# Plain fp32 products for a few contraction tiles of both projections, and the adaLN gate vector staged in four pieces

A Trainium2 kernel in Tile, reviewed for correctness before it was run.

## The reference

~~~python
import jax, jax.numpy as jnp
from jax import lax
import numpy as np
D_MODEL = 4096
BATCH = 1
SEQ = 256
DEPTH = 1
HEAD_DIM = 128
D_MIX = D_MODEL
W_A = D_MIX // 2
W_B = D_MIX - W_A
N_GROUPS_A = W_A // HEAD_DIM
N_GROUPS_B = W_B // HEAD_DIM
CONV_A = 3
CONV_B = 31
D_IN = 4 * W_A + 3 * W_B
SPLITS = (W_A, 2 * W_A, 3 * W_A, 4 * W_A, 4 * W_A + W_B, 4 * W_A + 2 * W_B)
EPS = 1e-6
kernel_name = "hymba_style_conv_hybrid_adaln"
def _rmsnorm(x, g):
    xf = x.astype(jnp.float32)
    y = xf * lax.rsqrt(jnp.mean(xf * xf, axis=-1, keepdims=True) + EPS)
    return (y * g.astype(jnp.float32)).astype(x.dtype)
def _layernorm(x, g, b):
    xf = x.astype(jnp.float32)
    mu = jnp.mean(xf, axis=-1, keepdims=True)
    xc = xf - mu
    var = jnp.mean(xc * xc, axis=-1, keepdims=True)
    y = xc * lax.rsqrt(var + EPS) * g.astype(jnp.float32) + b.astype(jnp.float32)
    return y.astype(x.dtype)
def _causal_depthwise_conv(u, w):
    k, ch = w.shape
    return lax.conv_general_dilated(
        u, w[:, None, :].astype(u.dtype),
        window_strides=(1,), padding=((k - 1, 0),),
        dimension_numbers=("NWC", "WIO", "NWC"),
        feature_group_count=ch)
def setup_inputs(seed: int = 0) -> dict:
    key = jax.random.key(seed)
    ks = jax.random.split(key, 14)
    f32 = jnp.float32
    x = jax.random.normal(ks[0], (BATCH, SEQ, D_MODEL), f32)
    c = jax.random.normal(ks[1], (BATCH, D_MODEL), f32)
    norm_g = 1.0 + 0.01 * jax.random.normal(ks[2], (DEPTH, D_MODEL), f32)
    w_ada = 0.5 * D_MODEL ** -0.5 * jax.random.normal(ks[3], (DEPTH, D_MODEL, 3 * D_MODEL), f32)
    b_ada = 0.01 * jax.random.normal(ks[4], (DEPTH, 3 * D_MODEL), f32)
    w_in = D_MODEL ** -0.5 * jax.random.normal(ks[5], (DEPTH, D_MODEL, D_IN), f32)
    conv_a_w = CONV_A ** -0.5 * jax.random.normal(ks[6], (DEPTH, CONV_A, W_A), f32)
    conv_b_w = CONV_B ** -0.5 * jax.random.normal(ks[7], (DEPTH, CONV_B, W_B), f32)
    conv_b_b = 0.01 * jax.random.normal(ks[8], (DEPTH, W_B), f32)
    ln_b_g = 1.0 + 0.01 * jax.random.normal(ks[9], (DEPTH, W_B), f32)
    ln_b_b = 0.01 * jax.random.normal(ks[10], (DEPTH, W_B), f32)
    w_out = D_MIX ** -0.5 * jax.random.normal(ks[11], (DEPTH, D_MIX, D_MODEL), f32)
    final_g = 1.0 + 0.01 * jax.random.normal(ks[12], (D_MODEL,), f32)
    return {"x": x, "c": c, "norm_g": norm_g, "w_ada": w_ada, "b_ada": b_ada,
            "w_in": w_in, "conv_a_w": conv_a_w, "conv_b_w": conv_b_w,
            "conv_b_b": conv_b_b, "ln_b_g": ln_b_g, "ln_b_b": ln_b_b,
            "w_out": w_out, "final_g": final_g}
def reference(x, c, norm_g, w_ada, b_ada, w_in, conv_a_w, conv_b_w, conv_b_b,
              ln_b_g, ln_b_b, w_out, final_g):
    c_act = jax.nn.silu(c)
    for l in range(DEPTH):
        mod = c_act @ w_ada[l] + b_ada[l]
        shift, scale, gate = jnp.split(mod, 3, axis=-1)
        h = _rmsnorm(x, norm_g[l]) * (1.0 + scale[:, None, :]) + shift[:, None, :]
        proj = jnp.einsum("bsd,de->bse", h, w_in[l])
        a_b, a_c, a_x, a_z, b_v, b_g, b_z = jnp.split(proj, SPLITS, axis=-1)
        y_a = a_b * _causal_depthwise_conv(a_c * a_x, conv_a_w[l]) * jax.nn.silu(a_z)
        u = b_v * jax.nn.sigmoid(b_g)
        u = _causal_depthwise_conv(u, conv_b_w[l]) + conv_b_b[l]
        y_b = jax.nn.silu(_layernorm(u, ln_b_g[l], ln_b_b[l])) * jax.nn.silu(b_z)
        y = jnp.concatenate([y_a, y_b], axis=-1)
        x = x + gate[:, None, :] * jnp.einsum("bse,ed->bsd", y, w_out[l])
    return _rmsnorm(x, final_g)
_first_inputs = setup_inputs
def setup_inputs(seed=0):
    import zlib
    import numpy as np
    out = dict(_first_inputs(seed))
    spreads = {}
    factors = {}
    for name, (base, spread) in spreads.items():
        noise = np.random.default_rng([zlib.crc32(name.encode()), seed]).standard_normal(out[name].shape)
        drawn = base * np.exp(spread * noise) if base else spread * noise
        out[name] = __import__('jax').numpy.asarray(drawn.astype(out[name].dtype))
    for name, factor in factors.items():
        out[name] = (out[name] * factor).astype(out[name].dtype)
    return out
_narrow_inputs = setup_inputs
def setup_inputs(seed=0):
    out = dict(_narrow_inputs(seed))
    wider = {'norm_g': 12.0,
     'b_ada': 7.54,
     'conv_b_b': 12.0,
     'ln_b_g': 12.0,
     'ln_b_b': 12.0,
     'final_g': 6.48}
    for name, times in wider.items():
        mean = out[name].mean()
        out[name] = (mean + times * (out[name] - mean)).astype(out[name].dtype)
    return out
_drawn_inputs = setup_inputs
def setup_inputs(seed=0):
    import zlib
    import numpy as np
    out = dict(_drawn_inputs(seed))
    spreads = {}
    factors = {'conv_b_b': 2.865, 'ln_b_g': 4.431, 'ln_b_b': 5.396}
    for name, (base, spread) in spreads.items():
        noise = np.random.default_rng([zlib.crc32(name.encode()), seed]).standard_normal(out[name].shape)
        drawn = base * np.exp(spread * noise) if base else spread * noise
        out[name] = __import__('jax').numpy.asarray(drawn.astype(out[name].dtype))
    for name, factor in factors.items():
        out[name] = (out[name] * factor).astype(out[name].dtype)
    return out
~~~

## The kernel before

This version passed the check below.

~~~python
import itertools
from contextlib import ExitStack
import numpy as np
import concourse.bacc as bacc
import concourse.bass as bass
import concourse.tile as tile
from concourse import mybir
from concourse._compat import with_exitstack
from concourse.bass_utils import run_bass_kernel_spmd
from concourse.masks import make_identity
F32 = mybir.dt.float32
F32R = mybir.dt.float32r
AF = mybir.ActivationFunctionType
ALU = mybir.AluOpType
P = 128
D = 4096
S = 256
NS = S // P
KT = D // P
CT = 512
NE = 7 * 2048 // CT
NDT = D // CT
NB = 16
TAPS = 31
EPS = 1e-6
BLOCKS = (2, 4, 4, 4, 6, 6, 6)
ALONE = 15
EARLY = {1: 14}
KD = 2
AHEAD = 2
ROW = 2048
FILL = 40
HOLD = 5
UNIT = 1.363
FIRST = 29.0
RATE = 0.375
W_LOAD = 0.2622
ADA_LOAD = 1.0486
LOW_PART = 0.57
ADA_SUM = 2.42
SLACK = 3.0
H_LEAD = (10, 6, 5, 4, 3)
H_DUE = 10
A_STEP = 4
CONV_END = 74
NORM_AT = 76
NORM_STEP = 2
LOAD_AT = 2
TILE_STEP = 3
O_BADA = 0
O_G = O_BADA + 64
O_CAW = O_G + 32
O_CBW = O_CAW + 48
O_CBB = O_CBW + NB * TAPS
O_LNG = O_CBB + NB
O_LNB = O_LNG + NB
O_BGATE = O_LNB + NB
PK = O_BGATE + KT
def _segments():
    order = [20, 16, 21, 17, 22, 18, 23, 19]
    order += [e + i for i in range(4) for e in (4, 8, 12, 0)]
    order += [24, 25, 26, 27]
    segs, done = [], dict.fromkeys(order, 0)
    for b in range(len(BLOCKS)):
        for n, e in enumerate(order if (len(BLOCKS) - 1 - b) % 2 == 0 else order[::-1]):
            k0, k1 = done[e], sum(BLOCKS[:b + 1]) - (KD if n < EARLY.get(b, 0) else 0)
            if b == 0 and n < ALONE:
                k1 = 1
            done[e] = k1
            if n == 0 and b:
                segs[-1][0], segs[-1][3] = b, k1
            else:
                segs.append([b, e, k0, k1])
    return segs
def _steps(k0, k1):
    cuts = [k0] + [k for k in range(k0 + 1, k1) if k % KD == 0] + [k1]
    return [(a, b - a) for a, b in zip(cuts, cuts[1:])]
SEGS = _segments()
FIRST_USE = {}
_t = 0
for _, _, _k0, _k1 in SEGS:
    for _k, _n in _steps(_k0, _k1):
        for _i in range(_n):
            FIRST_USE.setdefault(_k + _i, _t)
        _t += _n
@with_exitstack
def decoder_block(ctx: ExitStack, tc: tile.TileContext, x, c, w_mod, w_gate, w_in, w_out, xt, pk, final_g, out):
    nc = tc.nc
    first = ctx.enter_context(tc.tile_pool(name="first", bufs=1))
    pks = first.tile([P, PK], F32, name="pks")
    first.tile([P, 16], F32, name="filler")
    split = ctx.enter_context(tc.tile_pool(name="split", bufs=3))
    const = ctx.enter_context(tc.tile_pool(name="const", bufs=1))
    const.tile([P, FILL], F32, name="fill")
    big = ctx.enter_context(tc.tile_pool(name="big", bufs=34))
    cbc = ctx.enter_context(tc.tile_pool(name="cbc", bufs=1))
    raws = ctx.enter_context(tc.tile_pool(name="raws", bufs=4))
    rows = ctx.enter_context(tc.tile_pool(name="rows", bufs=3))
    dram = ctx.enter_context(tc.tile_pool(name="dram", bufs=1, space=bass.MemoryType.DRAM))
    pmm = ctx.enter_context(tc.tile_pool(name="pmm", bufs=3, space=bass.MemoryType.PSUM))
    pms = ctx.enter_context(tc.tile_pool(name="pms", bufs=2, space=bass.MemoryType.PSUM))
    def bigt(name, shape=(P, 2, 512), dtype=F32):
        return big.tile(list(shape), dtype, tag="a", name=name)
    def misc(name, shape=(P, 512)):
        return pms.tile(list(shape), F32, tag="m", name=name)
    def pst(name):
        return pmm.tile([P, NS, CT], F32, tag="ps", name=name)
    nc.scalar.dma_start(pks, pk)
    ident = const.tile([P, P], F32, name="ident")
    make_identity(nc, ident)
    ones = const.tile([P, P], F32, name="ones")
    nc.gpsimd.memset(ones, 1.0)
    mean_w = const.tile([P, P], F32, name="mean_w")
    nc.gpsimd.memset(mean_w, 1.0 / (NB * P))
    dummy = const.tile([P, 1], F32, name="dummy")
    caw = pks[:, O_CAW:O_CAW + 48].rearrange("p (t k) -> p t k", k=3)
    cbw = pks[:, O_CBW:O_CBW + NB * TAPS].rearrange("p (t k) -> p t k", k=TAPS)
    xv = x[0].rearrange("(s p) d -> p s d", p=P)
    ov = out[0].rearrange("(s p) d -> p s d", p=P)
    def table(func):
        nc.scalar.activation(out=dummy, in_=ones[:, 0:1], func=func)
    def rsqrt_steps(y, v, t):
        def root():
            nc.scalar.activation(out=t, in_=v, func=AF.Sqrt)
        def rest():
            nc.vector.reciprocal(out=y, in_=t)
            nc.vector.tensor_tensor(out=t, in0=y, in1=y, op=ALU.mult)
            nc.vector.tensor_tensor(out=t, in0=t, in1=v, op=ALU.mult)
            nc.vector.tensor_scalar(out=t, in0=t, scalar1=-0.5, scalar2=1.5, op0=ALU.mult, op1=ALU.add)
            nc.vector.tensor_tensor(out=y, in0=y, in1=t, op=ALU.mult)
        return root, rest
    plan = [(w_in[e], k, n) for _, e, k0, k1 in SEGS for k, n in _steps(k0, k1)]
    end_in = sum(n for _, _, n in plan)
    start_last = sum(k1 - k0 for b, _, k0, k1 in SEGS if b < len(BLOCKS) - 1)
    conv_end = end_in + CONV_END
    plan += [(w_out[dt], k0 + k, KD) for k0 in (0, KT // 2) for dt in range(NDT) for k in range(0, KT // 2, KD)]
    loaded = []
    step = 0
    now = 0
    queue = []
    filler = []
    vec = load = 0.0
    def put(t, f, cost=0.0):
        queue.append((t, cost, f))
        queue.sort(key=lambda e: e[0])
    def spread(work, start, end, cost=0.0):
        for i, f in enumerate(work):
            put(start + i * (end - start) / len(work), f, cost)
    def run_due():
        nonlocal vec, load
        t = FIRST + UNIT * now
        while queue and queue[0][0] <= now:
            _, cost, f = queue.pop(0)
            vec = max(vec, t - SLACK) + cost
            f()
        while filler:
            due, mb, cost, f = filler[0]
            if due > now and (max(vec, t - SLACK) + cost > t + UNIT * KD or max(load, t - SLACK) + mb / RATE > t + UNIT):
                break
            filler.pop(0)
            vec = max(vec, t - SLACK) + cost
            load = max(load, t - SLACK) + mb / RATE
            f()
    def load_w(i):
        nonlocal vec, load
        src, k, n = plan[i]
        raw = raws.tile([P, KD, CT], F32, tag="r", name=f"w{i}_r")
        part = slice(k % KD, k % KD + n)
        nc.sync.dma_start(raw[:, part], src[k // KD][:, part])
        if 0 <= i - len(plan) + KT // 2 // KD < HOLD:
            hi, lo = (bigt(f"w{i}_{t}", (P, KD, CT), F32R) for t in "hl")
        else:
            hi, lo = (split.tile([P, KD, CT], F32R, tag=t, name=f"w{i}_{t}") for t in "hl")
        nc.scalar.copy(hi[:, part], raw[:, part])
        nc.vector.tensor_tensor(out=lo[:, part], in0=raw[:, part], in1=hi[:, part].bitcast(F32), op=ALU.subtract)
        t = FIRST + UNIT * now
        vec = max(vec, t - SLACK) + LOW_PART * n
        load = max(load, t - SLACK) + W_LOAD * n / RATE
        return hi, lo
    def next_w():
        while len(loaded) <= min(step + AHEAD, len(plan) - 1):
            loaded.append(load_w(len(loaded)))
        return loaded[step]
    def advance():
        nonlocal step, now
        now += plan[step][2]
        step += 1
    def products(ps, act, parts, k0, n, first, last, tokens=range(NS), seeded=False):
        hi, lo = parts
        for k in range(k0, k0 + n):
            f, l = first and k == k0, last and k == k0 + n - 1
            for s in tokens:
                out = ps[s] if isinstance(ps, list) else ps[:, s]
                ah, al = (act[k][:, h, s * P:(s + 1) * P] for h in range(2))
                i = k % KD
                nc.tensor.matmul(out, ah, hi[:, i], start=f, stop=False, skip_group_check=seeded)
                nc.tensor.matmul(out, ah, lo[:, i], start=False, stop=False, skip_group_check=seeded)
                nc.tensor.matmul(out, al, hi[:, i], start=False, stop=l, skip_group_check=seeded)
    def hi_part(dst, src):
        nc.scalar.copy(dst[:, :, 0], src)
    def lo_part(dst, src):
        nc.vector.tensor_tensor(out=dst[:, :, 1], in0=src, in1=dst[:, :, 0].bitcast(F32), op=ALU.subtract)
    modT = const.tile([P, 64], F32, name="modT")
    gscT = const.tile([P, KT], F32, name="gscT")
    gateT = const.tile([P, KT], F32, name="gateT")
    pts = const.tile([P, 4], F32, name="pts")
    part_no = itertools.count()
    cB = cbc.tile([P, D], F32, name="cB")
    def ada_steps(name, srcs, bias, dst):
        at = next(part_no) % 4
        pt = pts[:, at:at + 1]
        def piece(q):
            raw = rows.tile([P, ROW], F32, tag="r", name=f"{name}_{q}")
            nc.sync.dma_start(raw, srcs[q])
            nc.vector.tensor_tensor_reduce(out=raw, in0=raw, in1=cB[:, q * ROW:(q + 1) * ROW], scale=1.0, scalar=pt if q else bias, op0=ALU.mult, op1=ALU.add, accum_out=dst if q else pt)
        return [lambda q=q: piece(q) for q in range(D // ROW)]
    def mod_steps(k):
        def scale(f):
            f()
            nc.vector.scalar_tensor_tensor(out=gscT[:, k:k + 1], in0=modT[:, 32 + k:33 + k], scalar=1.0, in1=pks[:, O_G + k:O_G + k + 1], op0=ALU.add, op1=ALU.mult)
        work = []
        for t in (1, 0):
            col = 32 * t + k
            work += ada_steps(f"mod{k}_{t}", w_mod[k, t], pks[:, O_BADA + col:O_BADA + col + 1], modT[:, col:col + 1])
        work[1] = lambda f=work[1]: scale(f)
        return work
    gate_d = dram.tile([D], F32, name="gate_d")
    gate = {}
    def gate_steps():
        return [f for k in range(KT) for f in ada_steps(f"gate{k}", w_gate[k], pks[:, O_BGATE + k:O_BGATE + k + 1], gateT[:, k:k + 1])]
    def gate_store():
        ps = misc("gate_ps", (P, P))
        row = bigt("gate_row", (P, P))
        def turn():
            nc.tensor.transpose(ps[:KT], gateT, ident)
        def store():
            nc.scalar.copy(row[:KT], ps[:KT])
            nc.scalar.dma_start(gate_d.rearrange("(k p) -> k p", p=P), row[:KT])
        turn()
        put(now + 2 * KD, store)
    act_h = {}
    def h_steps(ks):
        st = {}
        n = len(ks)
        def fetch():
            st["x"] = bigt(f"xc{ks[0]}", (P, n, S))
            nc.sync.dma_start(st["x"], xt[:, ks[0]:ks[0] + n])
        def by_token():
            nc.vector.tensor_tensor(out=st["x"], in0=st["x"], in1=rstd.unsqueeze(1).broadcast_to([P, n, S]), op=ALU.mult)
        def by_channel():
            for i, k in enumerate(ks):
                nc.scalar.activation(out=st["x"][:, i], in_=st["x"][:, i], func=AF.Identity, scale=gscT[:, k:k + 1], bias=modT[:, k:k + 1])
        def high():
            st["h"] = bigt(f"hT{ks[0]}", (P, n, 2, S), F32R)
            hi_part(st["h"], st["x"])
        def low():
            lo_part(st["h"], st["x"])
            for i, k in enumerate(ks):
                act_h[k] = st["h"][:, i]
        return [(fetch, 0.0), (by_token, 0.3 * n + 0.05), (by_channel, 0.0), (high, 0.0), (low, 0.3 * n + 0.05)]
    crow = [bigt(f"crow{q}", (P, 1024)) for q in range(4)]
    for q in range(4):
        nc.sync.dma_start(crow[q][:1], c[:, q * 1024:(q + 1) * 1024])
    xn = []
    for q in range(4):
        for s in range(NS):
            t = bigt(f"xn{q}_{s}", (P, 1024))
            nc.sync.dma_start(t, xv[:, s, q * 1024:(q + 1) * 1024])
            xn.append(t)
    sums = const.tile([P, NS, 8], F32, name="sums")
    table(AF.Silu)
    def row_squares(i):
        total = sums[:, i % 2, i // 2:i // 2 + 1]
        if i % 2 == 0:
            nc.scalar.activation(out=xn[i], in_=xn[i], func=AF.Square, accum_out=total)
        else:
            nc.vector.tensor_tensor_reduce(out=xn[i], in0=xn[i], in1=xn[i], scale=1.0, scalar=0.0, op0=ALU.mult, op1=ALU.add, accum_out=total)
    row_squares(0)
    for q in range(4):
        ps = pst(f"cps{q}")
        for h in range(2):
            nc.tensor.matmul(ps[:, h], ones[:1], crow[q][:1, h * CT:(h + 1) * CT], start=True, stop=True)
        nc.scalar.activation(out=cB[:, q * 1024:(q + 1) * 1024], in_=ps, func=AF.Silu)
        for i in ((1, 2, 3), (4, 5), (6, 7), ())[q]:
            row_squares(i)
    table(AF.Sqrt)
    tiny = const.tile([P, 3, NS], F32, name="tiny")
    v, y, t = (tiny[:, i] for i in range(3))
    root, rest = rsqrt_steps(y, v, t)
    first_mod = mod_steps(0)
    first_h = h_steps([0])
    nc.vector.tensor_reduce(out=v, in_=sums[:, :, :4], axis=mybir.AxisListType.X, op=ALU.add)
    nc.vector.tensor_scalar(out=v, in0=v, scalar1=1.0 / D, scalar2=EPS, op0=ALU.mult, op1=ALU.add)
    root()
    first_mod[0]()
    rest()
    yb = bigt("yb", (P, NS, P))
    for s in range(NS):
        nc.vector.tensor_scalar(out=yb[:, s], in0=ones, scalar1=y[:, s:s + 1], scalar2=None, op0=ALU.mult)
    rstd = const.tile([P, S], F32, name="rstd")
    ps = misc("rstd_ps", (P, S))
    for s in range(NS):
        nc.tensor.matmul(ps[:, s * P:(s + 1) * P], yb[:, s], ident, start=True, stop=True)
    nc.scalar.copy(rstd, ps)
    table(AF.Silu)
    first_h[0][0]()
    first_mod[1]()
    first_h[1][0]()
    first_mod[2]()
    first_mod[3]()
    loaded.append(load_w(0))
    for f, _ in first_h[2:]:
        f()
    vec = load = FIRST - SLACK
    work = [f for k in range(1, KT) for f in mod_steps(k)]
    gates_due = end_in + KT // 2 * NDT - 20
    need = [(FIRST_USE[k] - H_DUE, len(work) * k // (KT - 1)) for k in range(1, KT)]
    work += gate_steps()
    need.append((gates_due, len(work)))
    hull = [(-3.0, 0)]
    while hull[-1][1] < len(work):
        t0, n0 = hull[-1]
        hull.append(max((p for p in need if p[1] > n0), key=lambda p: ((p[1] - n0) / max(p[0] - t0, 0.1), p[0])))
    for n, f in enumerate(work):
        filler.append((float(np.interp(n + 1, [d for _, d in hull], [t for t, _ in hull])), ADA_LOAD, ADA_SUM, f))
    put(gates_due + 4, gate_store)
    for ks in [[1]] + [[k, k + 1] for k in range(KD, KT, KD)]:
        for (f, cost), lead in zip(h_steps(ks), H_LEAD):
            put(FIRST_USE[ks[0]] - lead, f, cost)
    yT = {}
    def split_y(j, src):
        t = bigt(f"yT{j}", (P, 2, 2, S), F32R)
        for i in range(2):
            yT[2 * j + i] = t[:, i]
        return (lambda: hi_part(t, src)), (lambda: lo_part(t, src))
    def silu_gate_A(i):
        p, q = acc[4 + i], acc[i]
        tiles, pss = {}, {}
        def turn(j):
            cc = slice(j * P, (j + 1) * P)
            ps = pss[j] = misc(f"psA{4 * i + j}", (P, 2, S))
            for s in range(NS):
                nc.tensor.transpose(ps[:, 0, s * P:(s + 1) * P], p[:, s, cc], ident)
                nc.tensor.transpose(ps[:, 1, s * P:(s + 1) * P], q[:, s, cc], ident)
        def tap(j):
            if j % 2 == 0:
                tiles[j // 2] = bigt(f"yfA{i}_{j}", (P, 2, S))
            nc.scalar.activation(out=tiles[j // 2][:, j % 2], in_=pss[j][:, 0], func=AF.Copy, scale=caw[:, 4 * i + j, 2:3])
        def rest(j):
            y, ct = tiles[j // 2][:, j % 2], 4 * i + j
            for sh in (1, 2):
                nc.vector.scalar_tensor_tensor(out=y[:, sh:], in0=pss[j][:, 0, :S - sh], scalar=caw[:, ct, 2 - sh:3 - sh], in1=y[:, sh:], op0=ALU.mult, op1=ALU.add)
            nc.vector.tensor_tensor(out=y, in0=y, in1=pss[j][:, 1], op=ALU.mult)
            if j % 2 == 1:
                hi, lo = split_y(2 * i + j // 2, tiles[j // 2])
                put(now + 2, hi)
                put(now + 4, lo, 0.65)
        t = now + 4
        for j in range(4):
            put(t + A_STEP * j, lambda j=j: turn(j))
            put(t + A_STEP * j + 0.1, lambda j=j: tap(j))
            put(t + A_STEP * j + 2, lambda j=j: rest(j), 1.15)
    uT, cv, zB = {}, {}, {}
    conv_start = None
    def glu_B(i):
        nonlocal conv_start
        v = acc[16 + i]
        pss = {}
        def turn(h):
            ps = pss[h] = misc(f"psU{i}_{h}", (P, 2, S))
            for j in range(2):
                for s in range(NS):
                    nc.tensor.transpose(ps[:, j, s * P:(s + 1) * P], v[:, s, (2 * h + j) * P:(2 * h + j + 1) * P], ident)
        def keep(h):
            if h == 0:
                uT[i] = bigt(f"uT{i}", (P, 4, S))
            nc.scalar.copy(uT[i][:, 2 * h:2 * h + 2], pss[h])
        def tap():
            o = cv[i] = bigt(f"cv{i}", (P, 4, S))
            for j in range(4):
                ct = 4 * i + j
                nc.scalar.activation(out=o[:, j], in_=uT[i][:, j], func=AF.Identity, scale=cbw[:, ct, TAPS - 1:TAPS], bias=pks[:, O_CBB + ct:O_CBB + ct + 1])
        for h in range(2):
            put(now + 4 + 2 * h, lambda h=h: turn(h))
            put(now + 4.1 + 2 * h, lambda h=h: keep(h))
        put(now + 8, tap)
        conv_start = conv_start or now + 10
        w = (conv_end - conv_start) / 4
        for sh in range(1, TAPS):
            t = max(now + 10, conv_start + i * w)
            t += (sh - 1) * (conv_start + (i + 1) * w - t) / (TAPS - 1)
            put(t, lambda sh=sh, t=t: conv_tap(i, sh, t), 1.4 if sh % 5 == 0 else 0.0)
    def conv_tap(i, sh, at):
        u, o = uT[i], cv[i]
        if sh % 5 == 0:
            for j in range(4):
                nc.vector.scalar_tensor_tensor(out=o[:, j, sh:], in0=u[:, j, :S - sh], scalar=cbw[:, 4 * i + j, TAPS - 1 - sh:TAPS - sh], in1=o[:, j, sh:], op0=ALU.mult, op1=ALU.add)
            return
        pr = bigt(f"pr{i}_{sh}", (P, 4, S))
        for j in range(4):
            nc.scalar.activation(out=pr[:, j, sh:], in_=u[:, j, :S - sh], func=AF.Copy, scale=cbw[:, 4 * i + j, TAPS - 1 - sh:TAPS - sh])
        def add():
            nc.vector.tensor_tensor(out=o[:, :, sh:], in0=o[:, :, sh:], in1=pr[:, :, sh:], op=ALU.add)
        put(at + 2, add, 1.15)
    def norm_B():
        st = {}
        def pair(name, src, a, b):
            def f():
                if name not in st:
                    st[name] = bigt(f"{name}_t", (P, 4, S))
                nc.vector.tensor_tensor(out=st[name], in0=src(a) if a is not None else st[name], in1=src(b), op=ALU.add)
            return f
        def fold(name):
            t = st[name]
            nc.vector.tensor_tensor(out=t[:, :2], in0=t[:, :2], in1=t[:, 2:], op=ALU.add)
        def mean(name):
            ps = st[name + "_ps"] = misc(f"{name}_ps", (P, S))
            for j in range(2):
                nc.tensor.matmul(ps, mean_w, st[name][:, j], start=j == 0, stop=j == 1)
        def center(i):
            nc.vector.tensor_tensor(out=cv[i], in0=cv[i], in1=st["mu_ps"].unsqueeze(1).broadcast_to([P, 4, S]), op=ALU.subtract)
        def square(i):
            st[i] = bigt(f"sq{i}", (P, 4, S))
            nc.scalar.activation(out=st[i], in_=cv[i], func=AF.Square)
        def var():
            t = st["st"] = bigt("ln_st", (P, 3, S))
            nc.vector.tensor_scalar(out=t[:, 0], in0=st["var_ps"], scalar1=EPS, scalar2=None, op0=ALU.add)
            table(AF.Sqrt)
        def root():
            st["rest"] = rsqrt_steps(st["st"][:, 1], st["st"][:, 0], st["st"][:, 2])
            st["rest"][0]()
            table(AF.Silu)
        def scale(i):
            nc.vector.tensor_tensor(out=cv[i], in0=cv[i], in1=st["st"][:, 1:2].broadcast_to([P, 4, S]), op=ALU.mult)
        def silu(i):
            for j in range(4):
                ct = 4 * i + j
                nc.scalar.activation(out=cv[i][:, j], in_=cv[i][:, j], func=AF.Silu, scale=pks[:, O_LNG + ct:O_LNG + ct + 1], bias=pks[:, O_LNB + ct:O_LNB + ct + 1])
        cvs = cv.__getitem__
        yield 0, pair("mu", cvs, 0, 1), 1.15
        yield 1, pair("mu", cvs, None, 2), 1.15
        yield 2, pair("mu", cvs, None, 3), 1.15
        yield 2.1, lambda: fold("mu"), 0.6
        yield 4, lambda: mean("mu"), 0.0
        for i in range(4):
            yield 5 + i, lambda i=i: center(i), 1.2
            yield 6.1 + i, lambda i=i: square(i), 0.0
        yield 8, pair("var", st.__getitem__, 0, 1), 1.15
        yield 9, pair("var", st.__getitem__, None, 2), 1.15
        yield 10, pair("var", st.__getitem__, None, 3), 1.15
        yield 10.1, lambda: fold("var"), 0.6
        yield 12, lambda: mean("var"), 0.0
        yield 13, var, 0.4
        yield 13.1, root, 0.0
        yield 14, lambda: st["rest"][1](), 3.2
        for i in range(4):
            yield 15 + i, lambda i=i: scale(i), 1.15
            yield 16.1 + i, lambda i=i: silu(i), 0.0
    def gate_B(i, h):
        z, o = zB[i], cv[i]
        st = {}
        def turn():
            ps = st["ps"] = misc(f"psZ{i}_{h}", (P, 2, S))
            for j in range(2):
                for s in range(NS):
                    nc.tensor.transpose(ps[:, j, s * P:(s + 1) * P], z[:, s, (2 * h + j) * P:(2 * h + j + 1) * P], ident)
        def gated():
            nc.vector.tensor_tensor(out=o[:, 2 * h:2 * h + 2], in0=o[:, 2 * h:2 * h + 2], in1=st["ps"], op=ALU.mult)
            st["split"] = split_y(8 + 2 * i + h, o[:, 2 * h:2 * h + 2])
        return turn, gated, lambda: st["split"][0](), lambda: st["split"][1]()
    acc = {}
    pending = []
    def seed(n):
        _, e, k0, _ = SEGS[n]
        ps = pst(f"ps{k0}_{e}")
        if k0:
            nc.scalar.copy(ps, acc[e])
        return ps
    def take(e, k1, ps):
        if e not in acc:
            acc[e] = bigt(f"acc{e}")
        other = {8: (e - 4, e - 4), 0: (e + 12, e), 16: (e + 4, e)}.get(e // 4 * 4)
        if k1 == KT and other:
            a, dst = (acc[j] for j in other)
            nc.vector.tensor_tensor(out=dst, in0=ps, in1=a, op=ALU.mult)
        else:
            func = AF.Copy
            if k1 == KT:
                func = AF.Sigmoid if 20 <= e < 24 else AF.Silu if e >= 24 or 12 <= e < 16 else AF.Copy
            nc.scalar.activation(out=acc[e], in_=ps, func=func)
        if k1 < KT:
            return
        if 16 <= e < 20:
            glu_B(e - 16)
        elif e >= 24:
            zB[e - 24] = acc[e]
        elif e < 4:
            silu_gate_A(e)
    def begin_step():
        parts = next_w()
        while pending:
            pending.pop()()
        return parts
    ps = seed(0)
    for n, (b, e, k0, k1) in enumerate(SEGS):
        steps = _steps(k0, k1)
        for j, (k, m) in enumerate(steps):
            parts = begin_step()
            if j == max(len(steps) - 2, 0) and n + 1 < len(SEGS):
                ps_next = seed(n + 1)
            run_due()
            products(ps, act_h, parts, k, m, k == 0, k + m == k1, seeded=k0 > 0)
            advance()
        pending.append(lambda e=e, k1=k1, ps=ps: take(e, k1, ps))
        ps = ps_next
    for t, f, cost in norm_B():
        put(end_in + NORM_AT + NORM_STEP * t, f, cost)
    for i in range(4):
        for h in range(2):
            t = end_in + NORM_AT + NORM_STEP * (19.5 + 2 * i + h)
            put(t, lambda i=i, h=h, t=t: start_gate(i, h, t))
    def start_gate(i, h, t):
        turn, gated, hi, lo = gate_B(i, h)
        turn()
        put(t + 1.5, gated, 0.65)
        put(t + 2, hi)
        put(t + 4, lo, 0.65)
    res = {}
    def seed_b(dt):
        ps = pst(f"pb{dt}")
        nc.scalar.copy(ps, res[dt])
        return ps
    def take_a(dt, ps):
        res[dt] = bigt(f"o{dt}")
        nc.scalar.copy(res[dt], ps)
    for dt in range(NDT):
        ps = pst(f"pa{dt}")
        for k in range(0, KT // 2, KD):
            parts = begin_step()
            if dt == NDT - 1 and k == KD * 4:
                ps_next = seed_b(0)
            run_due()
            products(ps, yT, parts, k, KD, k == 0, k + KD == KT // 2)
            advance()
        pending.append(lambda dt=dt, ps=ps: take_a(dt, ps))
    fgb, resid = {}, {}
    def half(t, dt):
        return t[dt // 2][:, (dt % 2) * CT:(dt % 2 + 1) * CT].unsqueeze(1).broadcast_to([P, NS, CT])
    def finish_tile(dt, ps):
        o, xr = res[dt], resid[dt]
        g, fg = half(gate, dt), half(fgb, dt)
        def gated():
            nc.vector.tensor_tensor(out=o, in0=ps, in1=g, op=ALU.mult)
        def residual():
            nc.vector.tensor_tensor(out=o, in0=o, in1=xr, op=ALU.add)
        def squares():
            for s in range(NS):
                nc.scalar.activation(out=xr[:, s], in_=o[:, s], func=AF.Square, accum_out=sums[:, s, dt:dt + 1])
        def weighted():
            nc.vector.tensor_tensor(out=o, in0=o, in1=fg, op=ALU.mult)
        def ahead():
            table(AF.Sqrt)
            nc.vector.tensor_tensor(out=o, in0=o, in1=g, op=ALU.mult)
            nc.vector.tensor_tensor(out=o, in0=o, in1=xr, op=ALU.add)
        def last(s):
            t = scratch[:, s]
            nc.vector.tensor_tensor(out=t, in0=ps[s], in1=g[:, s], op=ALU.mult)
            nc.vector.tensor_tensor(out=o[:, s], in0=o[:, s], in1=t, op=ALU.add)
            nc.scalar.activation(out=t, in_=o[:, s], func=AF.Square, accum_out=sums[:, s, dt:dt + 1])
            nc.vector.tensor_tensor(out=o[:, s], in0=o[:, s], in1=fg[:, s], op=ALU.mult)
        if dt == NDT - 1:
            scratch = bigt(f"t{dt}")
            return [ahead] + [lambda s=s: last(s) for s in range(NS)]
        return [gated, residual, squares, weighted]
    def load_resid(dt):
        if dt % 2 == 0:
            t = fgb[dt // 2] = bigt(f"fg{dt // 2}", (P, 1024))
            nc.sync.dma_start(t, final_g[dt * CT:dt * CT + 1024].partition_broadcast(P))
            t = gate[dt // 2] = bigt(f"gate{dt // 2}", (P, 1024))
            nc.sync.dma_start(t, gate_d[dt * CT:dt * CT + 1024].partition_broadcast(P))
        xr = resid[dt] = bigt(f"xr{dt}")
        nc.sync.dma_start(xr, xv[:, :, dt * CT:(dt + 1) * CT])
    for dt in range(NDT):
        put(now + KT // 2 * dt + LOAD_AT, lambda dt=dt: load_resid(dt))
    def start_finish(dt, ps):
        work = finish_tile(dt, ps)
        for j, f in enumerate(work):
            put(now + 0.1 + TILE_STEP * j, f, 0.0 if j == 2 else 1.2)
    ps = ps_next
    for dt in range(NDT - 1):
        for k in range(KT // 2, KT, KD):
            parts = begin_step()
            if k + 2 * KD == KT and dt + 1 < NDT - 1:
                ps_next = seed_b(dt + 1)
            run_due()
            products(ps, yT, parts, k, KD, False, k + KD == KT, seeded=True)
            advance()
        pending.append(lambda dt=dt, ps=ps: start_finish(dt, ps))
        ps = ps_next
    pss = [pms.tile([P, CT], F32, tag="m", name=f"pb{NDT - 1}_{s}") for s in range(NS)]
    held = {}
    for k in range(KT // 2, KT, KD):
        held[k] = begin_step()
        run_due()
        if k == KT // 2 + 4 * KD:
            work = finish_tile(NDT - 1, pss)
        if k == KT - KD:
            work.pop(0)()
        products(pss, yT, held[k], k, KD, k == KT // 2, k + KD == KT, (0,))
        advance()
    now += 100
    run_due()
    for s in range(NS):
        if s == 1:
            for k in range(KT // 2, KT, KD):
                products(pss, yT, held[k], k, KD, k == KT // 2, k + KD == KT, (1,))
        work[s]()
        v, y, t = (const.tile([P, 1], F32, name=f"o_{n}{s}") for n in "vyt")
        nc.vector.tensor_reduce(out=v, in_=sums[:, s], axis=mybir.AxisListType.X, op=ALU.add)
        nc.vector.tensor_scalar(out=v, in0=v, scalar1=1.0 / D, scalar2=EPS, op0=ALU.mult, op1=ALU.add)
        for f in rsqrt_steps(y, v, t):
            f()
        for dt in range(NDT):
            o = res[dt][:, s]
            if dt % 3 == 1:
                nc.scalar.activation(out=o, in_=o, func=AF.Copy, scale=y)
            else:
                nc.vector.tensor_scalar(out=o, in0=o, scalar1=y, scalar2=None, op0=ALU.mult)
            nc.sync.dma_start(ov[:, s, dt * CT:(dt + 1) * CT], o)
def _columns(a):
    a = np.asarray(a)
    a = a.reshape(-1, P, *a.shape[1:])
    return np.ascontiguousarray(np.moveaxis(a, 1, 0)).reshape(P, -1)
def kernel(x, c, norm_g, w_ada, b_ada, w_in, conv_a_w, conv_b_w, conv_b_b, ln_b_g, ln_b_b, w_out, final_g):
    x, c, final_g = np.asarray(x), np.asarray(c), np.asarray(final_g)
    wa = np.asarray(w_ada)[0].reshape(D // ROW, ROW, 3, KT, P)
    arrays = {
        "x": x,
        "c": c,
        "w_mod": np.ascontiguousarray(wa[:, :, :2].transpose(3, 2, 0, 4, 1)),
        "w_gate": np.ascontiguousarray(wa[:, :, 2].transpose(2, 0, 3, 1)),
        "w_in": np.ascontiguousarray(np.asarray(w_in)[0].reshape(KT // KD, KD, P, NE, CT).transpose(3, 0, 2, 1, 4)),
        "w_out": np.ascontiguousarray(np.asarray(w_out)[0].reshape(KT // KD, KD, P, NDT, CT).transpose(3, 0, 2, 1, 4)),
        "xt": np.ascontiguousarray(x[0].reshape(S, KT, P).transpose(2, 1, 0)),
        "pk": np.concatenate([
            _columns(np.asarray(b_ada)[0, :2 * D]), _columns(norm_g[0]), _columns(np.asarray(conv_a_w)[0].T),
            _columns(np.asarray(conv_b_w)[0].T), _columns(conv_b_b[0]), _columns(ln_b_g[0]), _columns(ln_b_b[0]),
            _columns(np.asarray(b_ada)[0, 2 * D:]),
        ], axis=1),
        "final_g": final_g,
    }
    nc = bacc.Bacc("TRN2", target_bir_lowering=False, num_devices=1, dynamic_dma_scratch_size=1024)
    args = {}
    for name, a in arrays.items():
        args[name] = nc.dram_tensor(f"in_{name}", a.shape, mybir.dt.from_np(a.dtype), kind="ExternalInput").ap()
    args["out"] = nc.dram_tensor("out", x.shape, F32, kind="ExternalOutput").ap()
    with tile.TileContext(nc) as tc, tc.manual_schedule():
        decoder_block(tc, **args)
    r = run_bass_kernel_spmd(nc, [{f"in_{n}": a for n, a in arrays.items()}], core_ids=[0])
    return r.results[0]["out"]
~~~

## The change

Most contraction tiles are multiplied as three F32R products of split operands, and the splitting loads ScalarE and VectorE. For contraction tile 31 of the input projection and tiles 12 to 15 of the output projection, the change skips the split and runs one fp32 matmul on the raw weight and the unsplit activation. The gate sums are also divided into four quarters, each with its own due time, transpose, DRAM tile and store. The vector work after the conv inputs are complete can then be spread over a longer stretch.

~~~diff
--- before.py
+++ after.py
@@ -26,8 +26,10 @@
 BLOCKS = (2, 4, 4, 4, 6, 6, 6)
 ALONE = 15
 EARLY = {1: 14}
 KD = 2
+WHOLE_IN = (KT - 1,)
+WHOLE_OUT = (12, 13, 14, 15)
 AHEAD = 2
 ROW = 2048
 FILL = 40
 HOLD = 5
@@ -132,9 +134,11 @@
     plan = [(w_in[e], k, n) for _, e, k0, k1 in SEGS for k, n in _steps(k0, k1)]
     end_in = sum(n for _, _, n in plan)
     start_last = sum(k1 - k0 for b, _, k0, k1 in SEGS if b < len(BLOCKS) - 1)
     conv_end = end_in + CONV_END
+    last_vg = start_last + 8 * BLOCKS[-1]
     plan += [(w_out[dt], k0 + k, KD) for k0 in (0, KT // 2) for dt in range(NDT) for k in range(0, KT // 2, KD)]
+    steps_in = sum(len(_steps(k0, k1)) for _, _, k0, k1 in SEGS)
     loaded = []
     step = 0
     now = 0
     queue = []
@@ -154,30 +158,37 @@
             vec = max(vec, t - SLACK) + cost
             f()
         while filler:
             due, mb, cost, f = filler[0]
-            if due > now and (max(vec, t - SLACK) + cost > t + UNIT * KD or max(load, t - SLACK) + mb / RATE > t + UNIT):
+            if due > now and (now > last_vg or max(vec, t - SLACK) + cost > t + UNIT * KD or max(load, t - SLACK) + mb / RATE > t + UNIT):
                 break
             filler.pop(0)
             vec = max(vec, t - SLACK) + cost
             load = max(load, t - SLACK) + mb / RATE
             f()
     def load_w(i):
         nonlocal vec, load
         src, k, n = plan[i]
+        whole = WHOLE_IN if i < steps_in else WHOLE_OUT
+        ns = sum(j not in whole for j in range(k, k + n))
         raw = raws.tile([P, KD, CT], F32, tag="r", name=f"w{i}_r")
         part = slice(k % KD, k % KD + n)
         nc.sync.dma_start(raw[:, part], src[k // KD][:, part])
-        if 0 <= i - len(plan) + KT // 2 // KD < HOLD:
+        hi = lo = None
+        if not ns:
+            pass
+        elif 0 <= i - len(plan) + KT // 2 // KD < HOLD:
             hi, lo = (bigt(f"w{i}_{t}", (P, KD, CT), F32R) for t in "hl")
         else:
             hi, lo = (split.tile([P, KD, CT], F32R, tag=t, name=f"w{i}_{t}") for t in "hl")
-        nc.scalar.copy(hi[:, part], raw[:, part])
-        nc.vector.tensor_tensor(out=lo[:, part], in0=raw[:, part], in1=hi[:, part].bitcast(F32), op=ALU.subtract)
+        if ns:
+            part = slice(k % KD, k % KD + ns)
+            nc.scalar.copy(hi[:, part], raw[:, part])
+            nc.vector.tensor_tensor(out=lo[:, part], in0=raw[:, part], in1=hi[:, part].bitcast(F32), op=ALU.subtract)
         t = FIRST + UNIT * now
-        vec = max(vec, t - SLACK) + LOW_PART * n
+        vec = max(vec, t - SLACK) + LOW_PART * ns
         load = max(load, t - SLACK) + W_LOAD * n / RATE
-        return hi, lo
+        return hi, lo, raw
     def next_w():
         while len(loaded) <= min(step + AHEAD, len(plan) - 1):
             loaded.append(load_w(len(loaded)))
         return loaded[step]
@@ -185,15 +196,18 @@
         nonlocal step, now
         now += plan[step][2]
         step += 1
     def products(ps, act, parts, k0, n, first, last, tokens=range(NS), seeded=False):
-        hi, lo = parts
+        hi, lo, raw = parts
         for k in range(k0, k0 + n):
             f, l = first and k == k0, last and k == k0 + n - 1
             for s in tokens:
                 out = ps[s] if isinstance(ps, list) else ps[:, s]
+                i = k % KD
+                if act[k].dtype == F32:
+                    nc.tensor.matmul(out, act[k][:, s * P:(s + 1) * P], raw[:, i], start=f, stop=l, skip_group_check=seeded)
+                    continue
                 ah, al = (act[k][:, h, s * P:(s + 1) * P] for h in range(2))
-                i = k % KD
                 nc.tensor.matmul(out, ah, hi[:, i], start=f, stop=False, skip_group_check=seeded)
                 nc.tensor.matmul(out, ah, lo[:, i], start=False, stop=False, skip_group_check=seeded)
                 nc.tensor.matmul(out, al, hi[:, i], start=False, stop=l, skip_group_check=seeded)
     def hi_part(dst, src):
@@ -223,26 +237,27 @@
             col = 32 * t + k
             work += ada_steps(f"mod{k}_{t}", w_mod[k, t], pks[:, O_BADA + col:O_BADA + col + 1], modT[:, col:col + 1])
         work[1] = lambda f=work[1]: scale(f)
         return work
-    gate_d = dram.tile([D], F32, name="gate_d")
+    gate_d = [dram.tile([1024], F32, name=f"gate_d{q}") for q in range(4)]
     gate = {}
     def gate_steps():
         return [f for k in range(KT) for f in ada_steps(f"gate{k}", w_gate[k], pks[:, O_BGATE + k:O_BGATE + k + 1], gateT[:, k:k + 1])]
-    def gate_store():
-        ps = misc("gate_ps", (P, P))
-        row = bigt("gate_row", (P, P))
+    def gate_store(q):
+        ps = misc(f"gate_ps{q}", (P, P))
+        row = bigt(f"gate_row{q}", (P, P))
         def turn():
-            nc.tensor.transpose(ps[:KT], gateT, ident)
+            nc.tensor.transpose(ps[:8], gateT[:, 8 * q:8 * q + 8], ident)
         def store():
-            nc.scalar.copy(row[:KT], ps[:KT])
-            nc.scalar.dma_start(gate_d.rearrange("(k p) -> k p", p=P), row[:KT])
+            nc.scalar.copy(row[:8], ps[:8])
+            nc.scalar.dma_start(gate_d[q].rearrange("(k p) -> k p", p=P), row[:8])
         turn()
         put(now + 2 * KD, store)
     act_h = {}
     def h_steps(ks):
         st = {}
         n = len(ks)
+        ns = sum(k not in WHOLE_IN for k in ks)
         def fetch():
             st["x"] = bigt(f"xc{ks[0]}", (P, n, S))
             nc.sync.dma_start(st["x"], xt[:, ks[0]:ks[0] + n])
         def by_token():
@@ -251,13 +266,13 @@
             for i, k in enumerate(ks):
                 nc.scalar.activation(out=st["x"][:, i], in_=st["x"][:, i], func=AF.Identity, scale=gscT[:, k:k + 1], bias=modT[:, k:k + 1])
         def high():
             st["h"] = bigt(f"hT{ks[0]}", (P, n, 2, S), F32R)
-            hi_part(st["h"], st["x"])
+            hi_part(st["h"][:, :ns], st["x"][:, :ns])
         def low():
-            lo_part(st["h"], st["x"])
+            lo_part(st["h"][:, :ns], st["x"][:, :ns])
             for i, k in enumerate(ks):
-                act_h[k] = st["h"][:, i]
+                act_h[k] = st["h"][:, i] if i < ns else st["x"][:, i]
         return [(fetch, 0.0), (by_token, 0.3 * n + 0.05), (by_channel, 0.0), (high, 0.0), (low, 0.3 * n + 0.05)]
     crow = [bigt(f"crow{q}", (P, 1024)) for q in range(4)]
     for q in range(4):
         nc.sync.dma_start(crow[q][:1], c[:, q * 1024:(q + 1) * 1024])
@@ -312,19 +327,21 @@
     for f, _ in first_h[2:]:
         f()
     vec = load = FIRST - SLACK
     work = [f for k in range(1, KT) for f in mod_steps(k)]
-    gates_due = end_in + KT // 2 * NDT - 20
     need = [(FIRST_USE[k] - H_DUE, len(work) * k // (KT - 1)) for k in range(1, KT)]
-    work += gate_steps()
-    need.append((gates_due, len(work)))
+    gates = gate_steps()
+    for q in range(4):
+        gates_due = end_in + KT // 2 * (NDT + 2 * q) - 16
+        need.append((gates_due, len(work) + len(gates) * (q + 1) // 4))
+        put(gates_due + 6, lambda q=q: gate_store(q))
+    work += gates
     hull = [(-3.0, 0)]
     while hull[-1][1] < len(work):
         t0, n0 = hull[-1]
         hull.append(max((p for p in need if p[1] > n0), key=lambda p: ((p[1] - n0) / max(p[0] - t0, 0.1), p[0])))
     for n, f in enumerate(work):
         filler.append((float(np.interp(n + 1, [d for _, d in hull], [t for t, _ in hull])), ADA_LOAD, ADA_SUM, f))
-    put(gates_due + 4, gate_store)
     for ks in [[1]] + [[k, k + 1] for k in range(KD, KT, KD)]:
         for (f, cost), lead in zip(h_steps(ks), H_LEAD):
             put(FIRST_USE[ks[0]] - lead, f, cost)
     yT = {}
@@ -350,9 +367,11 @@
             y, ct = tiles[j // 2][:, j % 2], 4 * i + j
             for sh in (1, 2):
                 nc.vector.scalar_tensor_tensor(out=y[:, sh:], in0=pss[j][:, 0, :S - sh], scalar=caw[:, ct, 2 - sh:3 - sh], in1=y[:, sh:], op0=ALU.mult, op1=ALU.add)
             nc.vector.tensor_tensor(out=y, in0=y, in1=pss[j][:, 1], op=ALU.mult)
-            if j % 2 == 1:
+            if ct in WHOLE_OUT:
+                yT[ct] = y
+            elif j % 2 == 1:
                 hi, lo = split_y(2 * i + j // 2, tiles[j // 2])
                 put(now + 2, hi)
                 put(now + 4, lo, 0.65)
         t = now + 4
@@ -576,9 +595,9 @@
         if dt % 2 == 0:
             t = fgb[dt // 2] = bigt(f"fg{dt // 2}", (P, 1024))
             nc.sync.dma_start(t, final_g[dt * CT:dt * CT + 1024].partition_broadcast(P))
             t = gate[dt // 2] = bigt(f"gate{dt // 2}", (P, 1024))
-            nc.sync.dma_start(t, gate_d[dt * CT:dt * CT + 1024].partition_broadcast(P))
+            nc.sync.dma_start(t, gate_d[dt // 2].partition_broadcast(P))
         xr = resid[dt] = bigt(f"xr{dt}")
         nc.sync.dma_start(xr, xv[:, :, dt * CT:(dt + 1) * CT])
     for dt in range(NDT):
         put(now + KT // 2 * dt + LOAD_AT, lambda dt=dt: load_resid(dt))
~~~

## The check

The check is the build for the chip, then a run in the instruction-level simulator with its race detector on. The run must end, and the outputs must be finite and agree with the reference within bounds. The ways it can end:

A. it passes
B. a data race: two accesses to the same memory (SBUF, PSUM or DRAM) that nothing orders, a PSUM bank conflict among them
C. a semaphore race: a wait that different increments can meet, or an increment or clear that is not ordered with a wait and can change what the wait sees
D. deadlock or hang: instructions wait on each other for ever, whether the build finds the cycle, the simulator stops, or the run times out
E. NaN or inf turns up in an output or on the way
F. wrong values: finite, but they differ from the reference by more than the check allows
G. a read of memory that was never written or still holds another tile's data, or an access out of bounds
H. the build refuses the kernel: no space, an operand or instruction that the hardware rules do not allow, or a check of the builder such as low-precision accumulation
I. the chip stops the program with an error

## The review, before the run

**Slots of `big` (34, least trusted).** `act_h[31]` now points into `st["x"]`, so tile `xc30` stays live until step time 896. Before, it died after `low`. That is one more slot through the whole last block, so the peaks need counting.

The last block starts at 896 − (12 + 27·6) = 722.
- At 722 there are 28 `acc`, three old `hT` and three `xc`, which makes 34. This count is the same as before the change.
- From 730 there are 28 `acc`, three `hT` and `xc30`, which makes 32.
- At 762 there are 24 `acc`, 4 h/xc, `uT0`, `cv0`, `uT1`, `cv1`, `pr6` and `pr7`. The tap at 761.0 precedes the add at 761.17, so the count is 34.
- At 772 there are 22 `acc`, 4 h/xc, five uT/cv, `pr12`, `pr13` and the new `cv2`, which makes 34.
- At 774, `add` for 12 frees a slot before `pr14` takes one, so the count is 34.
- At 776 `take(19)` frees `acc[23]`. At 778 the seed of segment 8 is the last read of `acc[8]`. Later peaks are about 33 and then fall.

The pool is full but never over, and every freeing access is earlier in program order. In the output phase, `yfA3_*` stay live in place of `yT6` and `yT7`, so the count is equal.

**`raws` (4 slots).** TensorE now reads `raw` at its own step. With the slots counted in turn: The load that reuses slot i is step i+4, issued at step i+2 because `AHEAD = 2`, after those matmuls. Held tuples in the last tile keep a Python reference to `raw`, but k there is 16 to 31, so only `hi` and `lo` are read.

**Agreement of weights and activations.**
- Step k=30 has `ns` = 1: `hi[:, 0:1]` is written, and k=31 reads `raw[:, 1]`. The DMA fills that half because `part` is narrowed only afterwards.
- Output steps 12 and 14 have `ns` = 0, with `hi = lo = None`. All of `yT[12..15]` are F32 slices from `silu_gate_A(3)`, so the None values are never touched.
- `hT30` is half written, and only index 0 is read.
- `yT[15]` is set at 890, and its first use is after 896.

**Accumulation groups.** No whole tile is first in its group. Where k=31 or k=15 is last, `stop=l` sits on the single matmul. Fp32 accumulation with `start=False` was already used by `mean`. Seeded groups still rely on bits set by earlier full-width writes, and nothing here clears them.

**Gate quarters.** There are 64 pieces, 16 per quarter, and `need` is built before `work += gates`. The hull keeps each quarter's due time at or before `gates_due`. `run_due` forces due filler even when `now > last_vg`, and `gate_store` runs 6 later.
- Stores fall at 1018, 1050, 1082 and 1114. The loads fall at 1026, 1058, 1090 and 1122.
- Each quarter has its own named DRAM tile, so the store and load are ordered by tile tracking.
- Shapes agree: [128,8] to [8,128], and `gate_d[q]` viewed as 8×128.

**PSUM tag "m" (2 slots).** `gate_ps0` lives from 1014 to 1018 among the `start_gate` transposes at 1013, 1015 and 1017. Each of those is released by `gated` before the next begins, so at most two are live. The other three quarters have no neighbours, and `pb7_*` starts at 1136. The total stays 6 + 2 = 8 banks.

**Semaphores.** All waits are generated, and no manual ones were added. Each new dependency points backward in emission order.

**Builder.** `.partition_broadcast` is called on a whole DRAM tile. `rearrange` and `unsqueeze` are already called on whole tiles, so this is a small risk. The fp32 operands are both fp32, and N=512 fp32 is already used for `cB`. The Trainium skill's PSUM page limits one matmul output to one bank, and `ps[:, s]` is exactly that.

**Numerics.** A plain fp32 product should be no worse than the three-term split.

A 88%, B 1%, C 1%, D 4%, E 1%, F 1%, G 1%, H 3%, I 0%.
Forecast: A.

## The result

The version passed the check. It also gave the right result on a Trainium2 chip.

## Which parts matter

Each of these was run through the same check:

- the change without its part at lines 174 to 195 (from `nc.scalar.copy(hi[:, part], raw[:, part])`) of the kernel before: was refused by the build ("IndexError: too many indices for AP: access pattern is 2-dimensional, but 3 were indexed /   line 672, in kernel: decoder_block(tc, **args) /   line 526, in decoder_block: products(ps, act_h, parts, k, m, k == 0, k + m == k1, seeded=k0 > 0)")

## Why

**What the build actually needed.** `act_h[31]` is now `st["x"][:, i]`, a two-dimensional fp32 slice, while every other entry is a slice of an F32R tile with a high and a low plane. The run without the part from `nc.scalar.copy(hi[:, part], raw[:, part])` was refused with "too many indices for AP: access pattern is 2-dimensional, but 3 were indexed", at the input-projection call of `products`. The only line there that puts three indices on an activation is `ah, al = (act[k][:, h, s * P:(s + 1) * P] for h in range(2))`. The test `if act[k].dtype == F32:` followed by `continue` keeps the plain slice away from that line. That refusal came while the code was being traced, so it says nothing about slots, ordering or numerics.

**Weight and activation agree on every tile.** Steps are cut at even k, so 30 and 31 always travel together and `ns` is 1. The DMA fills both halves before `part` is narrowed to `slice(k % KD, k % KD + ns)`. Half 0 gets `hi` and `lo`, and k=31 reads `raw[:, 1]`.

- The loader and `h_steps` take only the count `ns` from the set and split the first half of the pair, which fits a whole tile that is the second of its pair. With 30 in `WHOLE_IN` instead of 31, both would still split 30 and leave 31 whole, so the operands would still agree but the tile left whole would not be the one named (not run).
- For output steps 12 and 14, `ns` is 0 and `hi = lo = None`. `silu_gate_A(3)` sets all of `yT[12]` to `yT[15]` to fp32 slices, so the None is never indexed.
- With 16 and 17 in `WHOLE_OUT`, `yT` would still be F32R there and `hi[:, i]` would index None (not run).

**`raws` has four slots.** Formerly the copy and the subtraction inside `load_w` were the last readers of `raw`. Now a matmul may be. Step s loads step s+2 through `min(step + AHEAD, len(plan) - 1)`, and the matmuls of s−2 and s−1 stand earlier in the code, so of the four slots only those of s and s+1 can still be held for later matmuls. With `AHEAD = 4` the load of step s+4 would stand before the matmuls of step s, so the slots would have to be counted anew (not run). The last output tile holds eight steps for its second token half, which is more than four slots. It is safe because its k run from 16 to 31 and no whole tile lies there.

**Gate quarters.** There are 124 mod pieces and 64 gate pieces. Quarter q must be summed by 1008 + 32q. The hull ends at (1104, 188), so the last piece is due exactly at 1104, and `due > now and (...)` lets due work through even after `last_vg`. The transpose comes at 1110, the store at 1114 and the load at 1122. The six units of lead matter: `run_due` empties `queue` before `filler`, so a transpose placed at `gates_due` itself would precede that last sum and read an unwritten column of `gateT` (not run).

**PSUM tag "m", two slots.** `gate_ps0` is written at step time 1014 and read at 1018. The gate transposes due at 1013, 1015 and 1017 run at 1014, 1016 and 1018, each after the previous `gated`. Two tiles are live at most.

**Accumulation.** `WHOLE_IN` and `WHOLE_OUT` hold no tile that opens a group. The single fp32 matmul carries `stop=l`, and it writes the same 128 partitions and 512 columns as the split products. The PSUM page of the Trainium skill describes accumulation as an add wherever the written bit is set, and earlier full-width writes set it.

**Not settled.** The pass fits the slot count in `big`, where `xc30` now lives until the input projection ends, but no run shows the peak. No run isolates the gate quarters, the `last_vg` rule or the numerical gain.

## On a chip

The result states that the version was also right on a Trainium2 chip, so the values are confirmed there for the run made. Seeded groups lean on written bits that, by the PSUM page of the Trainium skill, belong to physical PSUM and persist between kernels. In the code each accumulation slot is first used by a group with `start=True`, but nothing shown covers repeated runs after other kernels, or the speed.

## The review in hindsight

The forecast was right. What decided it was tying each new reader to an earlier release. For `raws` that was, with the slots counted in turn, "The load that reuses slot i is step i+4, issued at step i+2 because `AHEAD = 2`, after those matmuls". It also observed that the held steps have k from 16 to 31 and so never read `raw`. The gate times 1018 to 1122 and the two "m" slots were counted correctly.

The part left out in the extra run is the one the review covered under agreement of weights and activations. It checked that F32 slices and raw weights meet, and the refusal shows that this dispatch is indeed required.

One argument was thinner than it looked. "Fp32 accumulation with `start=False` was already used by `mean`" concerns a group made only of fp32 matmuls. The new groups mix F32R and fp32 matmuls in one accumulation, for which the kernel before has no example. The pass settles that case; the quoted precedent did not.

## What to carry to other kernels

When some tiles of a contraction take a different path, check that loader, activation producer and matmul all agree on the path of each tile. The run without the matmul side and the loader's narrowed split was refused at the first mismatched operand. When a staging buffer gains a later reader, recount its slots against the prefetch distance, including any loop that holds tiles for a second pass. When a vector is staged in pieces, compare the due time of each piece's last producer with the time of its first reader, and look at which of two queues is served first.
